# A change to a kernel

A Trainium2 kernel in raw Bass. Each change is traced through the code before it is run; then its result is given, and at the end why.

## The inputs

From the reference program:

~~~python
D_MODEL = 1024
BATCH = 1
SEQ = 256
DEPTH = 2
F32 = jnp.float32
EPS = 1e-6
NEG = -1e30
FORCE = 1e9
D_MIX = D_MODEL
D_LRU = D_MIX // 4
D_ATT = D_MIX // 2
D_CONV = D_MIX - D_LRU - D_ATT
LRU_BLOCKS = 4
LRU_BW = D_LRU // LRU_BLOCKS
LRU_CONV_W = 4
LRU_C = 8.0
HEAD_DIM = 64
N_HEADS = D_ATT // HEAD_DIM
N_KV = 2
GQA = N_HEADS // N_KV
KV_W = N_KV * HEAD_DIM
ROPE_THETA = 10000.0
CMP_LEN = 32
CMP_STRIDE = 16
CMP_HID = 256
SLC_LEN = 64
SLC_TOPN = 16
WINDOW = 512
Q_BLOCK = 128
CONV_K = 31
MOE_GROUPS = 4
MOE_EXPERTS = 4
MOE_TOPK = 2
MOE_HID = 512
IN_SIZES = [D_LRU, D_LRU, D_ATT, KV_W, KV_W, KV_W, KV_W, KV_W, KV_W, 3 * N_HEADS, 2 * D_CONV]
IN_COLS = sum(IN_SIZES)
kernel_name = 'hybrid_rglru_nsa_conformer_hmoe_adaln'
~~~

The reference program's inputs, by name, type and shape:

~~~text
x: float32 [1, 256, 1024]
c: float32 [1, 1024]
positions: int32 [1, 256]
ada_w: float32 [2, 1024, 6144]
ada_b: float32 [2, 6144]
norm1_g: float32 [2, 1024]
norm2_g: float32 [2, 1024]
w_in: float32 [2, 1024, 2328]
lru_conv_w: float32 [2, 4, 256]
lru_conv_b: float32 [2, 256]
lru_wa: float32 [2, 4, 64, 64]
lru_ba: float32 [2, 256]
lru_wx: float32 [2, 4, 64, 64]
lru_bx: float32 [2, 256]
lru_lambda: float32 [2, 256]
cmp_k_w1: float32 [2, 2048, 256]
cmp_k_w2: float32 [2, 256, 64]
cmp_v_w1: float32 [2, 2048, 256]
cmp_v_w2: float32 [2, 256, 64]
cmp_pos_k: float32 [2, 32, 64]
cmp_pos_v: float32 [2, 32, 64]
cnv_dw_w: float32 [2, 31, 256]
cnv_dw_b: float32 [2, 256]
cnv_ln_g: float32 [2, 256]
cnv_ln_b: float32 [2, 256]
out_norm_g: float32 [2, 1024]
w_out: float32 [2, 1024, 1024]
moe_rg_w: float32 [2, 1024, 4]
moe_rg_b: float32 [2, 4]
moe_re_w: float32 [2, 4, 1024, 4]
moe_re_b: float32 [2, 4, 4]
moe_w_gate: float32 [2, 4, 4, 1024, 512]
moe_w_up: float32 [2, 4, 4, 1024, 512]
moe_w_down: float32 [2, 4, 4, 512, 1024]
final_norm_g: float32 [1024]
~~~

## The kernel

This version passes the check below. Parts that the changes do not touch are left out, as marked.

~~~python
import numpy as np
import concourse.bass as bass
from concourse import mybir
from contextlib import ExitStack
P = 128
D = 1024
S = 256
TT = S // P
L = 2
KD = D // P
D_LRU, D_ATT, D_CONV = 256, 512, 256
HD, NH, NKV = 64, 8, 2
# ... lines 13 to 21 left out
CH = 512
# ... lines 23 to 26 left out
NC6 = 6 * D
# ... lines 28 to 38 left out
PARAM, NPARAM = layout([("n1g", KD), ("n2g", KD), ("adab", 4 * KD), ("lcw", 2 * LRU_W), ("lcb", 2), ("ba", 2),
# ... lines 40 to 97 left out
    def loop(self, turn, per):
        self.turn, self.per, self.start = turn, per, dict(self.n)
    def end(self, turns):
        for name, n in self.n.items():
            if n != self.start.get(name, 0):
                assert n - self.start.get(name, 0) == self.per[name], (name, n - self.start.get(name, 0))
                self.n[name] += (turns - 1) * self.per[name]
        self.turn = None
PASS_SEMS = ("act_full", "act_free", "dve_full", "dve_free", "dve_steps", "sel_ready", "ys_ready", "hi_ready",
             "lo_ready", "split_free", "operand_hi", "xg_ready")
TURNS = {"act_full": 2, "act_free": NE + 2, "dve_full": 2 + NE + 1 + 4, "dve_free": 2 + NE + NE + 1 + 4,
         "dve_steps": 6, "sel_ready": 1, "ys_ready": 1, "hi_ready": 4 * 3 * NE, "lo_ready": 4 * 3 * NE,
         "split_free": 4 * 3 * NE, "operand_hi": NE + 1, "xg_ready": 1}
TURNS["act_jobs"], TURNS["dve_jobs"] = TURNS["act_free"], TURNS["dve_free"]
SEMS = ("consts", "c_in", "x_in", "late_in", "sc_ready", "bias_row", "acc_ready", "acc_read", "modcols", "norm_root", "xn_ready",
        "conv_sum", "conv_sq", "conv_sd", "conv_ln", "conv_silu", "conv_sq2", "lru_conv", "lru_at", "lru_q",
        "lru_root", "lru_sq", "rope_ready", "gate_th", "cmp_s", "cmp_p", "s_ready", "p_ready", "pT_read",
        "o_free", "att_ss", "att_root", "att_n", "y_ready", "lg_ready", "lg_exp", "top_d", "top_exp",
        "routed", "lam_a", "lam_e", "lam_w", "lam_ln", "angle", "trig", "x_done", "act_steps", "gain_in",
        "out_ready", "stored", "pool_steps")
# ... lines 118 to 124 stand in the diff
TURN = len(GROUP) // NSLOT
def place(l, name):
    c = BEFORE[l] + (HEADS[l].index(name) if name in HEADS[l] else len(HEADS[l]) + GROUP.index(name))
    return c % NSLOT, c // NSLOT
def build(nc, d, out):
    f32, i32, f32r = mybir.dt.float32, mybir.dt.int32, mybir.dt.float32r
    ALU, ACT, X = mybir.AluOpType, mybir.ActivationFunctionType, mybir.AxisListType.X
    ctx = ExitStack()
    with ctx:
        def sb(name, shape, dt=f32):
            return ctx.enter_context(nc.sbuf_tensor(name, shape, dt))
        def sems(names, prefix=""):
            return {n: ctx.enter_context(nc.semaphore(prefix + n)) for n in names}
        ring = [sb(f"ring{i}", [P, SLOT]) for i in range(NSLOT)]
        const = sb("const", [P, NCONST])
        param = [sb(f"param{l}", [P, NPARAM]) for l in range(L)]
        x = sb("x", [P, TT, D])
        xn = sb("xn", [P, TT, D])
        hT = sb("hT", [P, KD, S])
        yT = sb("yT", [P, KD, S])
        acc = sb("acc", [P, 3, D])
        grow = sb("grow", [P, D])
# ... lines 147 to 166 left out
        wh = [sb(f"wh{i}", [P, QT], f32r) for i in range(NQ)]
        wl = [sb(f"wl{i}", [P, QT], f32r) for i in range(NQ)]
        xgh, xgl = (sb(name, [P, KD, P], f32r) for name in ("xgh", "xgl"))
        hidTh, hidTl = ([sb(f"{name}{i}", [P, FH], f32r) for i in range(2)] for name in ("hidTh", "hidTl"))
        cacc = sb("cacc", [P, 2, S])
        lamb = sb("lamb", [P, L, 6])
        ltmp = sb("ltmp", [P, L, 12])
        mx = sb("mx", [P, NH, 4])
        sums = sb("sums", [P, TT, 3, NH])
        coef = sb("coef", [P, TT, 3, NH])
        cmx = sb("cmx", [P, NH])
        we = sb("we", [P, TT, NE])
        rt = sb("rt", [P, 256])
        flag = sb("flag", [1, 2], i32)
        sel = sb("sel", [P, TT, P])
        selT = sb("selT", [P, TT, P])
        wslot = sb("wslot", [P, NE])
        gcur = sb("gcur", [P, 8])
        arena = sb("arena", [P, 3072])
        silu = [arena[:, 0:512], arena[:, 512:1024]]
# ... lines 187 to 193 stand in the diff
        otmp = hT[:, 6:8, :].rearrange("p a b -> p (a b)")
        scmp = hT[:, 4, 0:NH * NCMP]
        pcT = hT[:, 5, 0:P]
        xc, thr, thi, av = (xn[:, i // 2, 512 * (i % 2):512 * (i % 2) + 512].rearrange("p (a b) -> p a b", a=2)
                            for i in range(4))
        tv = yT[:, 2:4, :]
        cu, cth, csq = (arena[:, 512 * i:512 * (i + 1)].rearrange("p (a b) -> p a b", a=2) for i in range(3))
        crs, crs2 = arena[:, 1536:1792], arena[:, 1792:2048]
        vcT = arena[:, 2048:2304]
        glg = arena[:, 2304:2816].rearrange("p (a b) -> p a b", a=2)
        lrs = arena[:, 2816:3072]
        ropa, ropb = arena[:, 0:512], arena[:, 512:1024]
        blkG = arena[:, 0:2 * LP * NKV * NCMP].rearrange("p (v k h n) -> p v k h n", v=2, k=LP, h=NKV)
        bank = [ctx.enter_context(nc.psum_tensor(f"bank{i}", [P, 512], f32)) for i in range(8)]
        opsum = bank[6:8]
        q = sems(SEMS + PASS_SEMS)
        second = [sems(PASS_SEMS, f"second{l}_") for l in range(L)]
        loaded = [ctx.enter_context(nc.semaphore(f"loaded{i}")) for i in range(NSLOT)]
        loaded2 = [[ctx.enter_context(nc.semaphore(f"second{l}_loaded{i}")) for i in range(3)] for l in range(L)]
        def C(name, rows=P):
# ... lines 214 to 237 left out
        def _(pe):
            n = Waits()
            mm = nc.tensor.matmul
            def proj_ch(b, l, name, c0, tiles, at=0):
                w = k3(slot_of(l, name)[:, :], KD) if name != "win" else \
                    k3(slot_of(l, name)[:, 0:KD * (C_WIN[1] - C_WIN[0])], KD)
                for i in range(tiles):
                    for k in range(KD):
                        last = mm(b[:, at + i * S:at + (i + 1) * S], w[:, k, c0 + i * P:c0 + (i + 1) * P],
                                  hT[:, k, :], start=(k == 0), stop=(k == KD - 1))
                return last
            def proj_tok(b, l, name, c0, width):
                w = k3(slot_of(l, name)[:, :], KD) if name != "win" else \
                    k3(slot_of(l, name)[:, 0:KD * (C_WIN[1] - C_WIN[0])], KD)
                for t in range(TT):
                    for k in range(KD):
                        last = mm(b[:, t * width:(t + 1) * width], hT[:, k, t * P:(t + 1) * P],
                                  w[:, k, c0:c0 + width], start=(k == 0), stop=(k == KD - 1))
                return last
            def arrived(l, name):
                s, before = place(l, name)
                pe.wait_ge(loaded[s], 16 * (before + 1))
            def job(which, key, m, n, signalled):
                full, free = which + "_full", which + "_free"
                pe.wait_ge(m[free], n(free))
                if signalled:
                    n(full)
                    written[key] = full, n.n[full]
                k = n.n[free]
                drained[key] = free, k + 3
                bank_of[key] = abank(k) if which == "act" else dbank(k)
                return bank_of[key]
            def act_job(*key, m=q, n=n, signalled=True):
                return job("act", key, m, n, signalled)
            def dve_job(*key, m=q, n=n, signalled=True):
                return job("dve", key, m, n, signalled)
            def wait_drained(*key, m=q, n=n):
                pe.wait_ge(*sem_at(m, drained[key], n.turn))
            def mod_cols(l, part):
                b = dve_job("cols", l, part)
                pe.wait_ge(q["acc_ready"], n("acc_ready"))
                for k in range(KD):
                    last = mm(b[:, k:k + 1], acc[:, (6 * l + part) % 3, k:D:KD], ones[:, 0:1], start=True, stop=True)
                last.then_inc(q["dve_full"], 1)
            def mod_row(part, l):
                pe.wait_ge(q["acc_ready"], n("acc_ready"))
                pe.wait_ge(q["bias_row"], n("bias_row", 16))
                for h in range(2):
                    b = act_job("row", l, part, h)
                    last = mm(b[:, :], ones, acc[:, (6 * l + part) % 3, h * CH:(h + 1) * CH], start=True, stop=False)
                    if h:
                        last.then_inc(q["acc_read"], 1)
                    last = mm(b[:, :], C("ones", 1), brow[part][:, h * CH:(h + 1) * CH], start=False, stop=True)
                    last.then_inc(q["act_full"], 1)
            def rows_to_hT(l, norm):
                pe.wait_ge(q["xn_ready"], n("xn_ready"))
                for j in range(KD // 2):
                    b = act_job("hT", l, norm, j) if j % 2 == 0 else dve_job("hT", l, norm, j)
                    for i in range(2):
                        for t in range(TT):
                            last = nc.tensor.transpose(b[:, i * S + t * P:i * S + (t + 1) * P],
                                                       xn[:, t, 2 * j + i:D:KD], ident)
                    last.then_inc(q["act_full" if j % 2 == 0 else "dve_full"], 1)
                wait_drained("hT", l, norm, 2)
                wait_drained("hT", l, norm, 3)
            def sum_rows(b, src, last_sem):
                for ct in range(2):
                    last = mm(b[:, 0:S], ones, src[:, ct, :], start=(ct == 0), stop=(ct == 1))
# ... lines 306 to 355 left out
            def gather(m, n, l, kind):
                pe.wait_ge(m["sel_ready"], n("sel_ready"))
                for ks in GATHER:
                    ring_of, name = (dve_job, "dve_full") if ks is GATHER[-1] else (act_job, "act_full")
                    b = ring_of(kind, l, "gather", ks[0], m=m, n=n)
                    for i, k in enumerate(ks):
                        for t in range(TT):
                            last = mm(b[:, i * P:(i + 1) * P], xn[:, t, k:D:KD], sel[:, t, :],
                                      start=(t == 0), stop=(t == TT - 1))
                    last.then_inc(m[name], 1)
            def moe_pass(m, n, l, kind):
# ... lines 367 to 379 left out
                def quarter(products):
                    i = n.n.get("hi_ready", 0) % NQ
                    pe.wait_ge(m["hi_ready"], n("hi_ready"))
                    for w, part in ((wh[i], 0), (wh[i], 1), (wl[i], 0)):
                        if w is wl[i]:
                            pe.wait_ge(m["lo_ready"], n("lo_ready"))
                        for dst, left, c, start, stop in products:
                            last = mm(dst, left[part], w[:, c:c + CH], start=start and w is wh[i] and part == 0,
# ... lines 388 to 390 left out
                def up(c, e):
                    b = (adrain if c == "g" else vdrain)(c, e, signalled=False)
                    for i in range(4):
                        quarter([(b[:, :], (xgh[:, k, :], xgl[:, k, :]), (k % 2) * CH, k == 0, k == KD - 1)
# ... lines 395 to 402 left out
                def down(e):
                    wait_drained(kind, l, "hidT", e, m=m, n=n)
                    for j in range(FH // P):
                        left = tuple(part[e % 2][:, j * P:(j + 1) * P] for part in (hidTh, hidTl))
                        quarter([(opsum[h][:, :], left, h * CH, e == 0 and j == 0, e == NE - 1 and j == FH // P - 1)
# ... lines 408 to 430 left out
                for t in range(TT):
                    for h in range(2):
                        b = vdrain("scatter", t, h)
                        mm(b[:, :], selT[:, t, :], ys[:, h * CH:(h + 1) * CH], start=True, stop=True)\
                            .then_inc(m["dve_full"], 1)
            pe.wait_ge(q["consts"], 32)
            mod_cols(0, 0)
            mod_cols(0, 1)
            for l in range(L):
                rows_to_hT(l, 0)
# ... lines 441 to 462 left out
                    w = W(l, name).rearrange("p (a b) -> p a b", a=2)
                    for ct in range(2):
                        last = mm(b[:, ct * S:(ct + 1) * S], w[:, ct, :], xc[:, ct, :], start=True, stop=True)
                    last.then_inc(q["act_full"], 1)
                b = dve_job("conv_mean", l)
                pe.wait_ge(q["conv_sum"], n("conv_sum"))
                sum_rows(b, cacc, "dve_full")
                arrived(l, "win")
                proj_ch(act_job("kw", l), l, "win", 0, 1).then_inc(q["act_full"], 1)
                proj_tok(act_job("vwin", l), l, "win", P, P + 3 * NH).then_inc(q["act_full"], 1)
                used["head", l, "win"] = written["vwin", l]
                wait_drained("kw", l)
                for lo, hi in ((0, 2), (2, 4), (4, 6), (6, 7)):
                    b = dve_job("rope", l, lo)
                    mm(b[:, 0:(hi - lo) * S], C("rot"), raw[:, lo:hi, :], start=True, stop=True)\
                        .then_inc(q["dve_full"], 1)
                b = act_job("conv_sd", l)
                pe.wait_ge(q["conv_sq"], n("conv_sq"))
                sum_rows(b, csq, "act_full")
# ... lines 482 to 487 stand in the diff
                    b = act_job("kcat", l, h)
                    mm(b[:, :], dup[:, h, :], raw[:, 5:7, :], start=True, stop=True).then_inc(q["act_full"], 1)
                for h in range(NKV):
# ... lines 491 to 496 stand in the diff
                wait_drained("blk", l, 1)
                for kv, name in enumerate(("cmpk", "cmpv")):
                    b = act_job(name, l)
                    arrived(l, name)
                    w = k3(slot_of(l, name)[:, :], LP)
                    for m_ in range(2):
                        for k in range(LP):
                            last = mm(b[:, m_ * 32:m_ * 32 + NKV * NCMP], w[:, k, m_ * P:(m_ + 1) * P],
                                      blkG[:, kv, k, :, :].rearrange("p a b -> p (a b)"),
                                      start=(k == 0), stop=(k == LP - 1))
                    last.then_inc(q["act_full"], 1)
                    used["head", l, name] = written[name, l]
                wait_drained("cmpv", l)
                b = act_job("kcmp", l)
                w2 = W(l, "w2k").rearrange("p (a b) -> p a b", a=2)
                for m_ in range(2):
                    last = mm(b[:, 0:NKV * NCMP], w2[:, m_, :], hidc[:, 0, m_, :], start=(m_ == 0), stop=(m_ == 1))
                last.then_inc(q["act_full"], 1)
                b = dve_job("vcmp", l)
                w2 = W(l, "w2v").rearrange("p (a b) -> p a b", a=2)
                for h in range(NKV):
                    for m_ in range(2):
                        last = mm(b[0:NCMP, h * HD:(h + 1) * HD], hidc[:, 1, m_, h * NCMP:(h + 1) * NCMP],
                                  w2[:, m_, :], start=(m_ == 0), stop=(m_ == 1))
                last.then_inc(q["dve_full"], 1)
                b = dve_job("vblk", l)
                wait_drained("vcmp", l)
                rep = C("rep", NCMP).rearrange("p (a b) -> p a b", a=2)
# ... lines 525 to 544 stand in the diff
                    name = "out" + str(h)
                    arrived(l, name)
                    w = k3(slot_of(l, name)[:, :], KD)
                    for t in range(TT):
                        b = dve_job("out", l, h, t)
                        for k in range(KD):
                            last = mm(b[:, :], yT[:, k, t * P:(t + 1) * P], w[:, k, :],
# ... lines 552 to 562 stand in the diff
                    for k in range(KD):
                        last = mm(b[:, t * NR:(t + 1) * NR], hT[:, k, t * P:(t + 1) * P], w[:, k, :],
                                  start=(k == 0), stop=(k == KD - 1))
                last.then_inc(q["dve_full"], 1)
                b = dve_job("ranks", l)
                pe.wait_ge(q["lg_ready"], n("lg_ready"))
                oh = rt[:, 0:TT * NG].rearrange("p (t g) -> p t g", t=TT)
                mm(b[:, 0:NG], C("tri"), oh[:, 0, :], start=True, stop=True)
                mm(b[:, NG:2 * NG], ones, oh[:, 0, :], start=True, stop=False)
                mm(b[:, NG:2 * NG], C("tri"), oh[:, 1, :], start=False, stop=True)
                mm(b[:, 2 * NG:3 * NG], ones, oh[:, 0, :], start=True, stop=False)
                mm(b[:, 2 * NG:3 * NG], ones, oh[:, 1, :], start=False, stop=True).then_inc(q["dve_full"], 1)
                gather(q, n, l, "first")
                with pe.Fori(0, NG) as g:
                    n.loop(g, TURNS)
                    moe_pass(q, n, l, "loop")
                    n.end(NG)
                n("xg_ready")
                pe.wait_ge(q["routed"], l + 1)
                full = pe.value_load(flag[0:1, 0:1], min_val=0, max_val=1)
# ... lines 583 to 587 left out
        def _(act):
# ... lines 589 to 599 left out
            def evac(dst, src_cols=512, rows=P):
                b = full()
                return A(dst, b[0:rows, 0:src_cols], ACT.Copy).then_inc(q["act_free"], 1)
            def row_roots():
                for t in range(TT):
                    last = A(arena[:, t * D:(t + 1) * D], x[:, t, :], ACT.Square, accum_out=stat[:, t:t + 1])
                step(last)
                own()
                A(stat[:, 2:4], stat[:, 0:2], ACT.Sqrt, bias=C("eps"), scale=1.0 / D).then_inc(q["norm_root"], 1)
            def rows_to_hT(norm):
                act.wait_ge(q["modcols"], n("modcols"))
                for j in (0, 2):
                    b = full()
                    for i in range(2):
                        k = 2 * j + i
                        last = A(hT[:, k, :], b[:, i * S:(i + 1) * S], ACT.Identity,
                                 bias=cols[:, 2 * norm, k:k + 1], scale=amul[:, norm, k:k + 1])
                    last.then_inc(q["act_free"], 1)
# ... lines 618 to 677 left out
            for l in range(L):
# ... lines 679 to 681 left out
                rows_to_hT(0)
                if l == 0:
                    act.wait_ge(q["angle"], n("angle"))
                    A(sinT[:, :], arena[:, 0:S], ACT.Sin)
                    A(cosT[:, :], arena[:, S:2 * S], ACT.Sin).then_inc(q["trig"], 1)
# ... lines 687 to 690 left out
                evac(cu)
                b = full()
                A(cth, b[:, :], ACT.Tanh, scale=0.5).then_inc(q["act_free"], 1)
                evac(xlp[:, :, LRU_W - 1:])
                b = full()
                A(glg, b[:, :], ACT.Gelu_apprx_tanh).then_inc(q["act_free"], 1)
                evac(raw[:, 0:2, :])
                evac(raw[:, 2:4, :])
                evac(raw[:, 4:6, :])
                evac(vcT, S)
                evac(vslc[:, :, :], TT * P)
                for i, dst in enumerate((thr, thi)):
                    b = full()
                    for ct in range(2):
                        last = A(dst[:, ct, :], b[:, ct * S:(ct + 1) * S], ACT.Tanh,
                                 bias=lamb[:, l, 2 + 2 * i + ct:3 + 2 * i + ct], scale=0.5)
                    last.then_inc(q["act_free"], 1)
                own_drain()
                for ct in range(2):
                    A(av[:, ct, :], thr[:, ct, :], ACT.Exp, bias=lamb[:, l, ct:ct + 1], scale=lamb[:, l, ct:ct + 1])
                for ct in range(2):
                    last = A(tv[:, ct, :], thr[:, ct, :], ACT.Tanh, bias=lamb[:, l, ct:ct + 1],
                             scale=lamb[:, l, ct:ct + 1])
# ... lines 714 to 719 stand in the diff
                act.wait_ge(q["lru_q"], n("lru_q"))
                A(thr, thr, ACT.Sqrt, scale=-1.0).then_inc(q["lru_root"], 1)
                b = full()
# ... lines 723 to 728 stand in the diff
                for ct in range(2):
                    last = A(cacc[:, ct, :], cacc[:, ct, :], ACT.Silu, bias=W(l, "lnb")[:, ct:ct + 1],
                             scale=W(l, "lng")[:, ct:ct + 1])
# ... lines 732 to 746 stand in the diff
                    A(scmp, scmp, ACT.Exp, scale=HD ** -0.5).then_inc(q["cmp_p"], 1)
                    for i in range(NH + 2):
                        if i < NH:
                            act.wait_ge(q["s_ready"], n("s_ready"))
                            for ty in range(2):
                                seg = sp[i % 3][:, ty * S:ty * S + w]
                                last = A(seg, seg, ACT.Exp, bias=mx[:, i, 2 + ty:3 + ty],
                                         accum_out=sums[:, t, 1 + ty, i:i + 1])
                            last.then_inc(q["p_ready"], 1)
                        if i == 1:
                            evac(pcT[0:NH * NCMP, :], P, NH * NCMP)
                        if i >= 2 and i % 2 == 0:
                            h = (l * TT + t) * NH + i - 2
                            if h >= 3:
                                act.wait_ge(q["pT_read"], h - 2)
                            evac(pT[(i - 2) % 3][:, 0:2 * w], 2 * w)
                for t in range(TT):
                    act.wait_ge(q["att_ss"], n("att_ss"))
                    A(astat[:, t, 1:2], astat[:, t, 0:1], ACT.Sqrt, bias=C("eps"), scale=1.0 / D_ATT)\
                        .then_inc(q["att_root"], 1)
                act.dma_start(brow[5], d["ada_b"][l:l + 1, 5 * D:6 * D]).then_inc(q["bias_row"], 16)
                act.wait_ge(q["x_done"], n("x_done"))
                row_roots()
                rows_to_hT(1)
                evac(grow[:, 0:CH])
                evac(grow[:, CH:D])
# ... lines 773 to 795 left out
            act.wait_ge(*sem_at(q, written["cols", L - 1, 4]))
# ... lines 797 to 800 left out
        def _(vec):
# ... lines 802 to 809 left out
            def do(ins, name="dve_steps"):
                step(ins, name)
                own(name)
# ... lines 813 to 823 left out
            def modulation(part):
                for h in range(2):
                    name = "ada" + str(2 * part + h)
# ... lines 827 to 829 left out
                    dst = acc[:, part, h * CH:(h + 1) * CH]
                    do(ts(dst, w[:, 0, :], sc[:, 0:1], None, ALU.mult))
                    for k in range(1, KD):
                        sig = "acc_ready" if h and k == KD - 1 else "dve_steps"
                        do(V.scalar_tensor_tensor(dst, w[:, k, :], sc[:, k:k + 1], dst, ALU.mult, ALU.add), sig)
                    used["head", 0, name] = (sig, made.n[sig])
            def mod_cols(l, col):
                b = full()
                do(V.tensor_tensor(cols[:, col, :], b[:, 0:KD], W(l, "adab")[:, col * KD:(col + 1) * KD], ALU.add), "dve_free")
            def gain_cols(l, norm, name):
                do(V.scalar_tensor_tensor(amul[:, norm, :], cols[:, 2 * norm + 1, :], 1.0, W(l, name),
                                          ALU.add, ALU.mult), "modcols")
            def normalize_rows():
                wait("norm_root")
                do(V.reciprocal(stat[:, 4:6], stat[:, 2:4]))
                for t in range(TT):
                    do(ts(xn[:, t, :], x[:, t, :], stat[:, 4 + t:5 + t], None, ALU.mult),
                       "xn_ready" if t == TT - 1 else "dve_steps")
            def rows_to_hT(norm):
                for j in (1, 3):
                    b = full()
                    for i in range(2):
                        k = 2 * j + i
                        step(ts(hT[:, k, :], b[:, i * S:(i + 1) * S], amul[:, norm, k:k + 1],
                                cols[:, 2 * norm, k:k + 1], ALU.mult, ALU.add), "dve_free" if i else "dve_steps")
# ... lines 855 to 908 left out
            def select_tokens():
                do(ts(gcur[:, 1:3], gsel, gcur[:, 0:1], None, ALU.is_equal))
                do(V.tensor_tensor(gcur[:, 3:5], gcur[:, 1:3], own1, ALU.mult))
                for t in range(TT):
                    do(ts(sel[:, t, :], C("iota"), gcur[:, 3 + t:4 + t], None, ALU.is_equal),
                       "sel_ready" if t == TT - 1 else "dve_steps")
# ... lines 915 to 922 left out
                def do(ins, name="dve_steps"):
                    step(ins, name)
                    vec.wait_ge(m[name], made.now(name))
# ... lines 926 to 935 left out
            def moe_pass(m, n, made, l, kind):
# ... lines 937 to 972 left out
                if kind == "loop":
                    do(ts(gcur[:, 0:1], gcur[:, 0:1], 1.0, None, ALU.add))
                    do(ts(gcur[:, 1:3], gsel, gcur[:, 0:1], None, ALU.is_equal))
                    do(V.tensor_tensor(gcur[:, 3:5], gcur[:, 1:3], own1, ALU.mult))
                    for t in range(TT):
                        step(ts(sel[:, t, :], C("iota"), gcur[:, 3 + t:4 + t], None, ALU.is_equal),
# ... lines 979 to 994 left out
                for h in range(2):
                    step(V.tensor_tensor(ys[:, h * CH:(h + 1) * CH], opsum[h][:, :],
                                         grow[:, h * CH:(h + 1) * CH], ALU.mult), "ys_ready" if h else "dve_steps")
                for t in range(TT):
                    for h in range(2):
                        b = full()
                        dst = x[:, t, h * CH:(h + 1) * CH]
# ... lines 1002 to 1005 left out
            def tables():
                vec.wait_ge(q["late_in"], 16 * L)
# ... lines 1008 to 1012 left out
                ang, rnd, r2 = arena[:, 0:S], arena[:, 2 * S:3 * S], arena[:, S:2 * S]
# ... lines 1014 to 1017 left out
                for part in (C1, C2, C3):
                    do(V.scalar_tensor_tensor(ang, rnd, -part, ang, ALU.mult, ALU.add))
# ... lines 1020 to 1024 left out
                for l in range(L):
                    do(V.scalar_tensor_tensor(ltmp[:, l, 0:2], W(l, "lam"), -1.0, W(l, "lam"), ALU.mult, ALU.max), "lam_a" if l == L - 1 else "dve_steps")
# ... lines 1027 to 1037 left out
                for l in range(L):
# ... lines 1039 to 1051 left out
            mod_cols(0, 0)
            mod_cols(0, 1)
            gain_cols(0, 0, "n1g")
            for l in range(L):
                if l:
                    normalize_rows()
                rows_to_hT(0)
# ... lines 1059 to 1115 left out
                wait_drained("conv_sd", l)
                do(V.reciprocal(crs, crs))
                do(V.tensor_tensor(cacc[:, :, :], cacc[:, :, :], crs.unsqueeze(1).to_broadcast([P, 2, S]),
                                   ALU.mult), "conv_ln")
                gn = W(l, "gn")
                wait_drained("lru_rms", l)
                do(V.reciprocal(lrs, lrs))
                for ct in range(2):
                    do(V.scalar_tensor_tensor(yT[:, ct, :], xc[:, ct, :], gn[:, ct:ct + 1], lrs,
                                              ALU.mult, ALU.mult), "y_ready" if ct else "dve_steps")
                for h in range(NKV):
                    b = full()
                    for kv in range(2):
                        src = b[:, kv * S:(kv + 1) * S].rearrange("p (m s r) -> p m s r", s=CMP_STRIDE // 2, r=2)
                        pos = W(l, "posk" if kv == 0 else "posv")
                        for r in range(2):
                            lo, hi = r * HD, (r + 1) * HD
                            for a in range(2):
                                step(V.tensor_tensor(
                                    blkG[lo:hi, kv, 8 * a:8 * a + 8, h, :],
# ... lines 1136 to 1141 stand in the diff
                do(ts(gates[:, :, :, :], gates[:, :, :, :], 0.5, 0.5, ALU.mult, ALU.add))
                wait_drained("conv_rms", l)
                do(V.reciprocal(crs2, crs2))
                for ct in range(2):
                    do(V.scalar_tensor_tensor(yT[:, 6 + ct, :], cacc[:, ct, :], gn[:, 6 + ct:7 + ct], crs2,
                                              ALU.mult, ALU.mult), "y_ready" if ct else "dve_steps")
                b = full()
                do(V.tensor_copy(vcmp[:, :, :], b[0:NCMP, 0:NKV * HD].rearrange("p (a b) -> p a b", a=NKV)),
                   "dve_free")
                b = full()
# ... lines 1152 to 1160 stand in the diff
                    do(ts(oatt[t], oatt[t], astat[:, t, 2:3], None, ALU.mult), "att_n")
                for t in range(TT):
# ... lines 1163 to 1170 stand in the diff
                        b = full()
# ... lines 1172 to 1177 stand in the diff
                    return rt[:, lo:lo + TT * NG].rearrange("p (t g) -> p t g", t=TT)
                def tv2(lo):
                    return rt[:, lo:lo + TT]
                def bc(ap):
                    return ap.unsqueeze(2).to_broadcast([P, TT, NG])
                def row4(name):
                    return C(name).unsqueeze(1).to_broadcast([P, TT, NG])
                def first_max(scores, top, onehot, scratch, index):
                    do(V.tensor_reduce(top, scores, X, ALU.max))
                    do(V.tensor_tensor(scratch, scores, bc(top), ALU.is_ge))
# ... lines 1188 to 1196 stand in the diff
                                   W(l, "rb").unsqueeze(1).to_broadcast([P, TT, NR]), ALU.add), "dve_free")
                first_max(lg[:, :, 0:NG], tv2(48), tg(0), tg(50), gsel)
                do(V.tensor_tensor(tg(50), lg[:, :, 0:NG], bc(tv2(48)), ALU.subtract))
                do(V.tensor_copy(tg(180), tg(0)), "lg_ready")
                prod = rt[:, 80:112].rearrange("p (t g e) -> p t g e", t=TT, g=NG)
                for t in range(TT):
                    do(V.tensor_tensor(prod[:, t, :, :], lg[:, t, NG:].rearrange("p (g e) -> p g e", g=NG),
                                       tg(0)[:, t, :].unsqueeze(2).to_broadcast([P, NG, NE]), ALU.mult))
                    do(V.tensor_reduce(tg(72)[:, t, :], prod[:, t, :, :].rearrange("p g e -> p e g"), X, ALU.add))
                first_max(tg(72), tv2(112), tg(114), tg(188), tv2(196))
                do(V.scalar_tensor_tensor(tg(122), tg(114), NEG, tg(72), ALU.mult, ALU.add))
                first_max(tg(122), tv2(130), tg(132), tg(188), tv2(196))
                do(V.tensor_tensor(tv2(140), tv2(130), tv2(112), ALU.subtract), "top_d")
                b = full()
# ... lines 1211 to 1216 stand in the diff
                do(V.tensor_reduce(rt[:, 169:170], rt[:, 160:164], X, ALU.add))
                do(V.tensor_copy(flag[:, :], rt[0:1, 168:170]), "routed")
                wait("lg_exp")
                do(V.tensor_reduce(tv2(68), tg(60), X, ALU.add))
                do(V.reciprocal(tv2(170), tv2(68)))
                wait("top_exp")
                do(ts(tv2(144), tv2(142), 1.0, None, ALU.add))
                do(V.reciprocal(tv2(146), tv2(144)))
                do(V.tensor_tensor(tv2(148), tv2(142), tv2(146), ALU.mult))
                do(V.tensor_tensor(tg(114), tg(114), bc(tv2(146)), ALU.mult))
# ... lines 1227 to 1234 stand in the diff
                gather(q, n, made, l, "first")
                with vec.Fori(0, NG) as g:
                    n.loop(g, TURNS)
                    made.loop(g, TURNS)
                    moe_pass(q, n, made, l, "loop")
                    n.end(NG)
                    made.end(NG)
                more = vec.value_load(flag[0:1, 0:1], min_val=0, max_val=1)
                with vec.If(more > 0):
                    m2, made2 = second[l], Waits()
                    credits(m2)
                    made2("dve_free", 3)
                    def do2(ins, name="dve_steps"):
                        ins.then_inc(m2[name], 1)
                        vec.wait_ge(m2[name], made2(name))
                    do2(V.tensor_copy(gcur[:, 0:1], rt[:, 169:170]))
                    do2(ts(own1, own1, -float(P), None, ALU.add))
                    do2(ts(gcur[:, 1:3], gsel, gcur[:, 0:1], None, ALU.is_equal))
                    do2(V.tensor_tensor(gcur[:, 3:5], gcur[:, 1:3], own1, ALU.mult))
                    for t in range(TT):
                        do2(ts(sel[:, t, :], C("iota"), gcur[:, 3 + t:4 + t], None, ALU.is_equal),
# ... lines 1256 to 1259 left out
                do(V.memset(gcur[:, 0:1], 0.0), "x_done")
# ... lines 1261 to 1263 left out
            for t in range(TT):
                do(V.scalar_tensor_tensor(xn[:, t, :], x[:, t, :], stat[:, 4 + t:5 + t], acc[:, 1, :],
                                          ALU.mult, ALU.mult), "out_ready")
        @block.gpsimd
        def _(pool):
            made = Waits()
            made("acc_ready", 2)
            def do(ins, name="pool_steps"):
                ins.then_inc(q[name], 1)
                pool.wait_ge(q[name], made(name))
            def modulation(l, part, names, last_use):
                pool.wait_ge(*last_use)
                for h, (ring_l, name) in enumerate(names):
# ... lines 1277 to 1280 left out
                    do(add(w, w, sc[:, :].unsqueeze(2).to_broadcast([P, KD, CH]), ALU.mult))
                    do(add(w[:, 0:4, :], w[:, 0:4, :], w[:, 4:8, :], ALU.add))
                    do(add(w[:, 0:2, :], w[:, 0:2, :], w[:, 2:4, :], ALU.add))
                    sig = "acc_ready" if h else "pool_steps"
                    do(add(acc[:, (6 * l + part) % 3, h * CH:(h + 1) * CH], w[:, 0, :], w[:, 1, :], ALU.add), sig)
                    used["head", ring_l, name] = (sig, made.n[sig])
            pool.wait_ge(q["sc_ready"], 1)
            for l in range(L):
                for part in range(2, 6):
                    last_use = {2: ("acc_read", 2 * l), 3: written["cols", l, 0], 4: written["cols", l, 1],
                                5: ("acc_read", 2 * l + 1)}[part]
                    if part == 2 and l == 0:
                        last_use = ("sc_ready", 1)
                    modulation(l, part, [(l, "ada" + str(2 * part + h)) for h in range(2)], sem_at(q, last_use))
                if l < L - 1:
                    for part in range(2):
                        modulation(l + 1, part, [(l, "next" + str(2 * part + h)) for h in range(2)],
                                   sem_at(q, written["cols", l, 3 + part]))
        @block.sync
        def _(sync):
            def source(l, name):
# ... lines 1302 to 1304 left out
                if kind == "ada":
                    c = CH * int(name[3:])
                    return d["ada_w"][l].rearrange("(p k) n -> p k n", k=KD)[:, :, c:c + CH]
# ... lines 1308 to 1310 left out
                if kind == "out":
                    c = CH * int(name[3:])
                    return d["w_out"][l].rearrange("(k p) n -> p k n", p=P)[:, :, c:c + CH]
# ... lines 1314 to 1332 left out
            for l in range(1, L):
                sync.dma_start(param[l][:, :], d["params"][l]).then_inc(q["late_in"], 16)
            first, rest = GROUP[:NSLOT], GROUP[NSLOT:]
            for l in range(L):
# ... lines 1337 to 1370 left out
            for t in range(TT):
                sync.wait_ge(q["out_ready"], t + 1)
                sync.dma_start(out[0, t * P:(t + 1) * P, :], xn[:, t, :]).then_inc(q["stored"], 16)
            sync.wait_ge(q["stored"], 16 * TT)
INS = ("moe_w_gate", "moe_w_up", "moe_w_down", "ada_w", "ada_b", "w_in", "w_out", "cmp_k_w1", "cmp_v_w1", "x")
def kernel(**inputs):
# ... lines 1377 to 1384 left out
    params = np.zeros((L, P, NPARAM), np.float32)
    for l in range(L):
# ... lines 1387 to 1390 left out
        put("n2g", dcol(a["norm2_g"][l]))
        put("adab", np.concatenate([dcol(a["ada_b"][l, i * D:(i + 1) * D]) for i in (0, 1, 3, 4)], 1))
# ... lines 1393 to 1412 left out
        rw = np.concatenate([a["moe_rg_w"][l], a["moe_re_w"][l].transpose(1, 0, 2).reshape(D, NG * NE)], 1)
# ... lines 1414 to 1422 left out
    arrays["final_norm_g"] = np.ascontiguousarray(np.broadcast_to(a["final_norm_g"], (P, D)))
# ... lines 1424 to 1429 left out
    out = nc.dram_tensor("out", (1, S, D), mybir.dt.float32, kind="ExternalOutput").ap()
# ... lines 1431 to 1433 left out
~~~

## The check

Each version is built for the chip and then run in the instruction-level simulator with its race detector on. The run must end, and the outputs must be finite and agree with the reference within bounds. A version can fail by a data race, a semaphore race, a deadlock, NaN or inf, wrong values, a read of memory that it has not written, or a refusal by the build. The simulator fills memory that was never written with NaN and refuses most reads of bytes that still belong to an earlier tile.

## Change 1, to the kernel above

~~~diff
--- before.py
+++ after.py
@@ -118,7 +118,7 @@
 OWN = ("conv", "ada4", "lru", "ada5", "q", "kv", "win", "ada6", "ada7", "cmpk", "cmpv", "ada8", "ada9", "ada10",
        "ada11")
 HEADS = [(("ada0", "ada1", "ada2", "ada3") if l == 0 else ()) + OWN +
-         (("next0", "next1", "out0", "out1", "next2", "next3") if l < L - 1 else ("out0", "out1")) for l in range(L)]
+         (("next0", "next1", "next2", "next3", "out0", "out1") if l < L - 1 else ("out0", "out1")) for l in range(L)]
 GATHER = ((0, 1, 2), (3, 4, 5), (6, 7))
 GROUP = ("g0", "u0", "g1", "u1", "d0", "g2", "u2", "d1", "g3", "u3", "d2", "d3")
 BEFORE = [sum(len(HEADS[i]) + NG * len(GROUP) for i in range(l)) for l in range(L)]
@@ -187,7 +187,7 @@
         hid = [arena[:, 1024:1536], arena[:, 1536:2048]]
         xg = arena[:, 2048:3072].rearrange("p (k c) -> p k c", c=P)
         ys = raw[:, 0:4, :].rearrange("p a b -> p (a b)")
-        brow = {2: xn[0:1, 1, :], 5: arena[0:1, 2 * D:3 * D]}
+        brow = {2: hT[0:1, 0:4, :].rearrange("p a b -> p (a b)"), 5: arena[0:1, 2 * D:3 * D]}
         sp = [arena[:, 512 * i:512 * (i + 1)] for i in range(3)]
         pT = [arena[:, 1536 + 512 * i:2048 + 512 * i] for i in range(3)]
         oatt = [hT[:, 2 * t:2 * t + 2, :].rearrange("p a b -> p (a b)") for t in range(TT)]
@@ -482,6 +482,7 @@
                 b = act_job("lru_rms", l)
                 pe.wait_ge(q["lru_sq"], n("lru_sq"))
                 sum_rows(b, thr, "act_full")
+                mod_row(2, l)
                 pe.wait_ge(q["rope_ready"], n("rope_ready"))
                 dup = C("dup").rearrange("p (a b) -> p a b", a=2)
                 for h in range(NKV):
@@ -491,6 +492,7 @@
                     b = dve_job("blk", l, h)
                     mm(b[:, 0:S], dup[:, h, :], raw[:, 4, :], start=True, stop=True)
                     mm(b[:, S:2 * S], dup[:, h, :], vcT, start=True, stop=True).then_inc(q["dve_full"], 1)
+                mod_cols(l, 3)
                 b = act_job("conv_rms", l)
                 pe.wait_ge(q["conv_sq2"], n("conv_sq2"))
                 sum_rows(b, csq, "act_full")
@@ -525,20 +527,18 @@
                 for h in range(NKV):
                     last = mm(b[0:NH * NCMP, 0:HD], rep[:, h, :], vcmp[:, h, :], start=(h == 0), stop=(h == NKV - 1))
                 last.then_inc(q["dve_full"], 1)
-                mod_row(2, l)
-                mod_cols(l, 3)
                 wait_drained("kcmp", l)
                 wait_drained("kcat", l, 1)
                 wait_drained("vblk", l)
                 for t in range(TT):
                     attention(l, t)
+                mod_cols(l, 4)
                 for t in range(TT):
                     b = dve_job("attT", l, t)
                     pe.wait_ge(q["att_n"], n("att_n"))
                     for j in range(D_ATT // P):
                         last = nc.tensor.transpose(b[:, j * P:(j + 1) * P], oatt[t][:, j * P:(j + 1) * P], ident)
                     last.then_inc(q["dve_full"], 1)
-                mod_cols(l, 4)
                 pe.wait_ge(q["y_ready"], n("y_ready", 2))
                 wait_drained("attT", l, 1)
                 for h in range(2):
@@ -552,11 +552,11 @@
                                       start=(k == 0), stop=(k == KD - 1))
                         last.then_inc(q["dve_full"], 1)
                     used["head", l, name] = written["out", l, h, TT - 1]
-                rows_to_hT(l, 1)
-                mod_row(5, l)
                 if l < L - 1:
                     mod_cols(l + 1, 0)
                     mod_cols(l + 1, 1)
+                rows_to_hT(l, 1)
+                mod_row(5, l)
                 b = dve_job("logits", l)
                 w = W(l, "rw").rearrange("p (k n) -> p k n", k=KD)
                 for t in range(TT):
@@ -714,6 +714,7 @@
                 last.then_inc(q["lru_at"], 1)
                 evac(raw[:, 6, :], S)
                 evac(vwin[:, :, :], TT * (P + 3 * NH))
+                act.dma_start(brow[2], d["ada_b"][l:l + 1, 2 * D:3 * D]).then_inc(q["bias_row"], 16)
                 own_drain()
                 A(gates[:, :, :, :].rearrange("p t h j -> p t (h j)"), vwin[:, :, P:], ACT.Tanh, scale=0.5)\
                     .then_inc(q["gate_th"], 1)
@@ -723,6 +724,8 @@
                 A(crs, b[:, 0:S], ACT.Sqrt, bias=C("eps"), scale=1.0 / D_CONV).then_inc(q["act_free"], 1)
                 b = full()
                 A(lrs, b[:, 0:S], ACT.Sqrt, bias=C("eps"), scale=1.0 / D_LRU).then_inc(q["act_free"], 1)
+                evac(grow[:, 0:CH])
+                evac(grow[:, CH:D])
                 evac(kcat[:, 0, :, :])
                 evac(kcat[:, 1, :, :])
                 act.wait_ge(q["conv_ln"], n("conv_ln"))
@@ -732,15 +735,11 @@
                 last.then_inc(q["conv_silu"], 1)
                 b = full()
                 A(crs2, b[:, 0:S], ACT.Sqrt, bias=C("eps"), scale=1.0 / D_CONV).then_inc(q["act_free"], 1)
-                act.wait_ge(q["y_ready"], 2 * l + 1)
-                act.dma_start(brow[2], d["ada_b"][l:l + 1, 2 * D:3 * D]).then_inc(q["bias_row"], 16)
                 for kv in range(2):
                     b = full()
                     A(hidc[:, kv, :, :], b[:, 0:64].rearrange("p (a b) -> p a b", a=2)[:, :, 0:NKV * NCMP],
                       ACT.Gelu_apprx_tanh).then_inc(q["act_free"], 1)
                 evac(kcmp[:, :], NKV * NCMP)
-                evac(grow[:, 0:CH])
-                evac(grow[:, CH:D])
                 for t in range(TT):
                     w = (t + 1) * P
                     act.wait_ge(q["cmp_s"], n("cmp_s"))
@@ -1136,6 +1135,7 @@
                                     src[lo:hi, a:a + NCMP, :, r].rearrange("p n s -> p s n"),
                                     pos[lo:hi, 8 * a:8 * a + 8].unsqueeze(2).to_broadcast([HD, 8, NCMP]), ALU.add),
                                      "dve_free" if kv and r and a else "dve_steps")
+                mod_cols(l, 2)
                 wait("conv_silu")
                 do(V.tensor_tensor(csq, cacc[:, :, :], cacc[:, :, :], ALU.mult), "conv_sq2")
                 wait("gate_th")
@@ -1152,9 +1152,10 @@
                 R = NH * NCMP
                 do(V.tensor_tensor(vblk[:, :, :], b[0:R, 0:HD].unsqueeze(1).to_broadcast([R, NH, HD]),
                                    C("blk", R).unsqueeze(2).to_broadcast([R, NH, HD]), ALU.mult), "dve_free")
-                mod_cols(l, 2)
                 for t in range(TT):
                     attention(l, t)
+                mod_cols(l, 3)
+                gain_cols(l, 1, "n2g")
                 for t in range(TT):
                     wait("att_root")
                     do(V.reciprocal(astat[:, t, 2:3], astat[:, t, 1:2]))
@@ -1163,8 +1164,6 @@
                     b = full()
                     do(V.tensor_tensor(yT[:, 2:6, t * P:(t + 1) * P], b[:, :].rearrange("p (a b) -> p a b", a=4),
                                        gn[:, 2:6].unsqueeze(2).to_broadcast([P, 4, P]), ALU.mult), "dve_free")
-                mod_cols(l, 3)
-                gain_cols(l, 1, "n2g")
                 wait_drained("row", l, 2, 1)
                 for h in range(2):
                     for t in range(TT):
@@ -1172,6 +1171,9 @@
                         dst = x[:, t, h * CH:(h + 1) * CH]
                         do(V.tensor_tensor(ropa, b[:, :], grow[:, h * CH:(h + 1) * CH], ALU.mult), "dve_free")
                         do(V.tensor_tensor(dst, dst, ropa, ALU.add), "x_done" if h and t else "dve_steps")
+                if l < L - 1:
+                    mod_cols(l + 1, 0)
+                    mod_cols(l + 1, 1)
                 normalize_rows()
                 rows_to_hT(1)
                 def tg(lo):
@@ -1188,9 +1190,6 @@
                     do(V.scalar_tensor_tensor(scratch, scratch, -1000.0, row4("gfar"), ALU.mult, ALU.add))
                     do(V.tensor_reduce(index, scratch, X, ALU.min))
                     do(V.tensor_tensor(onehot, row4("gidx"), bc(index), ALU.is_equal))
-                if l < L - 1:
-                    mod_cols(l + 1, 0)
-                    mod_cols(l + 1, 1)
                 lg = rt[:, 8:8 + TT * NR].rearrange("p (t n) -> p t n", t=TT)
                 b = full()
                 do(V.tensor_tensor(lg, b[:, 0:TT * NR].rearrange("p (t n) -> p t n", t=TT),
@@ -1211,6 +1210,8 @@
                 do(V.tensor_tensor(tg(150), b[:, 0:2 * NG].rearrange("p (t g) -> p t g", t=TT), tg(0), ALU.mult))
                 do(V.tensor_reduce(own1, tg(150), X, ALU.add))
                 do(ts(own1, own1, 1.0, None, ALU.add))
+                do(V.memset(gcur[:, 0:1], 0.0))
+                select_tokens()
                 do(ts(rt[:, 164:168], b[:, 2 * NG:3 * NG], float(P), None, ALU.is_gt), "dve_free")
                 do(V.tensor_reduce(rt[:, 168:169], rt[:, 164:168], X, ALU.max))
                 do(V.tensor_tensor(rt[:, 160:164], rt[:, 164:168], C("gidx"), ALU.mult))
@@ -1227,8 +1228,6 @@
                 do(V.tensor_tensor(tg(132), tg(132), bc(tv2(148)), ALU.mult))
                 do(V.tensor_tensor(tg(114), tg(114), tg(132), ALU.add))
                 do(V.tensor_tensor(we[:, :, :], tg(114), bc(tv2(170)), ALU.mult))
-                do(V.memset(gcur[:, 0:1], 0.0))
-                select_tokens()
                 wait_drained("row", l, 5, 1)
                 if l < L - 1:
                     gain_cols(l + 1, 0, "n1g")
~~~

### Trace

1. Hunks in order.
   - HEADS: layer 0 loads next2, next3 ahead of out0, out1 in the ring.
   - `brow[2]`: moves from xn row 0 to `hT[0:1, 0:4, :]`, 1024 floats.
   - PE: `mod_row(2)` goes after lru_rms, `mod_cols(l,3)` after blk, `mod_cols(l,4)` before attT; `mod_cols(l+1,0/1)` goes ahead of `rows_to_hT(l,1)` and `mod_row(5,l)`.
   - ACT: the bias DMA follows the vwin evacuation and loses its y_ready wait; the grow evacuations follow lrs.
   - DVE: the mod_cols calls and gain_cols move to match; `select_tokens` moves up among the ranks operations.

2. Do DVE bank jobs still pair? PE issues blk, cols 3, then later cols 4 after attention, attT, out, cols(l+1). DVE consumes blk, `mod_cols(l, 2)`, attention, `mod_cols(l, 3)`, attT, out, `mod_cols(l + 1, 0)`, `(l + 1, 1)`. Column 2 is part 3 and column 3 is part 4, so they pair. ACT jobs run conv_sd, lru_rms, row, row, kcat on both sides.

3. Does the bias DMA overwrite hT while PE reads it? PE's last projection is `proj_tok(act_job("vwin", l), ...)`, whose last matmul signals act_full. ACT evacuates vwin, which needs that signal, before `act.dma_start(brow[2], ...)`. The Trainium skill (TensorE) says matmuls complete in program order, so the earlier projections are finished. Closed.

4. Who next writes hT rows 0 to 3? oatt covers them; scmp uses row 4, pcT row 5, otmp 6:8. PE issues `mod_row(2, l)` before blk, vcmp and vblk. DVE consumes those jobs before `attention`, and their signals follow the row matmuls on PE. The bias read precedes any oatt write.

5. Does grow change too early? Its reader in the previous layer is the ys multiply; layer 1's hT evacuation waits on modcols and its PE transposes wait on xn_ready, both signalled by DVE later than that multiply. Closed.

6. Does the early `select_tokens` lack an input? own1 and gsel are made before it by waited DVE steps, and gcur[0] is cleared just before. sel_ready simply rises earlier; gather still follows ranks on PE. Closed.

7. Does the acc_ready count match the part that is read? Each use does `pe.wait_ge(q["acc_ready"], n("acc_ready"))`, one more per use. The producers signal once per part: DVE for parts 0, 1 (values 1, 2), then the pool in order 2, 3, 4, 5, next part 0, next part 1 (values 3 to 8).
   PE order in layer 0 now: cols(0,0)=1, cols(0,1)=2, row 2=3, cols 3=4, cols 4=5, cols(1,0)=6, cols(1,1)=7, row 5=8. The first five agree. cols(1,0) waits for 6, which is part 5's signal, though it reads acc slot 6%3=0, completed at 7. cols(1,1) waits for 7 and reads slot 7%3=1, completed at 8. Row 5 needs only 6 and over-waits harmlessly.

8. Can the ring supply the missing order? Positions in layer 0: next0 19, next1 20, next2 21, next3 22, out0 23, out1 24. If a slot reload follows the use NSLOT positions earlier, then with NSLOT 3 out0 follows next1's use (acc_ready 7) and out1 follows next2's use, a pool_steps value. PE waits for both arrivals, which would cover cols(1,0). For cols(1,1), next3's final add into `acc[:, 1, 512:1024]` remains uncovered. NSLOT's line and the reload loop are left out. NSLOT 2 would make out1 follow next3's use and close it; NSLOT 4 covers only next1. `loaded2` has three entries, which points to at least three slots.

9. Does other traffic cover it? The pool's next part 1 waits for `written["cols", l, 4]`, which orders its writes after an old read and not before the new read. `acc[:, ..., k:D:KD]` spans both halves. No printed DVE or ACT operation waits for the pool's signal at 8. The pool write and the PE read are thus unordered.

10. Could a hang come first? Part 5 needs acc_read from row 2, now earlier; next part 0 needs cols 3 and next part 1 needs cols 4, both before out on PE. The out loads behind next2/3 therefore proceed; no cycle appears.

11. Forecast: the matmuls of cols(1,1) read acc slot 1 after a wait one short, against the pool's write of the upper half. With the race detector on this would be reported as a data race ahead of any wrong value. The residual doubt is the hidden NSLOT.

Verdict before the run: it fails with a data race (chance of passing: 10 in 100).

### Result

The version failed with a data race.

~~~text
RaceCondition: Single-core race (core 0)
READ(acc) without proper synchronization with prior op WRITE(acc) which is Pool instruction #49, but this READ is only synchronized with Pool instructions through #45.
Prior Instruction I-7428 :  PL TensorTensor wait:S[pool_steps]>=38 out=[dt.float32@acc_set+1024:[[3072, 128], [1, 512]]] in=[dt.float32@ring1_set:[[4096, 128], [1, 512]], dt.float32@ring1_set+512:[[4096, 128], [1, 512]]] op=AluOpType.add  update:S[pool_steps]++1
Current Instruction I-701 :  PE Matmult wait:S[acc_ready]>=7 out=[dt.float32@bank4_set:[[512, 128], [1, 1]]] in=[dt.float32@const_set+128:[[1442, 128], [1, 1]], dt.float32@acc_set+1024:[[3072, 128], [8, 128]]] start_tensor_calc=True stop_tensor_calc=True tile_size=(128, 128) tile_position=(0, 0) 
~~~

## Trying a fix

Step 7 found this: the PE Matmult waiting `acc_ready`>=7 is `mod_cols(1, 1)`, reading slot 1 at `acc_set+1024`, while Pool #49 belongs to the part signalled at 8. Each wait must name its own part's count, `6 * l + part + 1`; `mod_cols(1, 0)` and `mod_row` need the same.

~~~diff
--- before.py
+++ after.py
@@ -276,10 +276,10 @@
             def mod_cols(l, part):
                 b = dve_job("cols", l, part)
-                pe.wait_ge(q["acc_ready"], n("acc_ready"))
+                pe.wait_ge(q["acc_ready"], 6 * l + part + 1)
                 for k in range(KD):
                     last = mm(b[:, k:k + 1], acc[:, (6 * l + part) % 3, k:D:KD], ones[:, 0:1], start=True, stop=True)
                 last.then_inc(q["dve_full"], 1)
             def mod_row(part, l):
-                pe.wait_ge(q["acc_ready"], n("acc_ready"))
+                pe.wait_ge(q["acc_ready"], 6 * l + part + 1)
                 pe.wait_ge(q["bias_row"], n("bias_row", 16))
                 for h in range(2):
~~~

The next layer's columns now wait for 7 and 8, and row 5 for 6, so every read follows both halves of its part. The stronger wait could hang, but next2 and next3 load before out0, and the pool needs only `cols(0, 4)`, issued before the attT transposes. Layer 1 keeps its counts 9 to 12. The moved `hT` bias row or left-out lines may still hide a second fault; that risk seems modest. Chance of passing: 83 in 100.

The patched version passed the check.

The pass confirms that waits named by part order the reads and bring no hang here; the patched version was not run on a chip. It cures the fault and gives up no part of the change. No run tested the `mod_row` hunk alone. The forecast's "the pool needs only `cols(0, 4)`" is false: part 5 also waits for row 2's `acc_read`, and next part 0 for `cols(0, 3)`. PE issues both before `cols(0, 4)`, so the conclusion that no hang follows stands.

## Why change 1 failed

By itself, a wait for at least a count proves a part complete only if the count is that part's place in the producers' order or a later one. Here DVE's two parts come first and the pool's fixed order sets the rest. Before the change row 5 came ahead of both next-layer columns, so PE's count of uses matched that order. The Trainium skill (architecture) says engines run in parallel and synchronize only through semaphores, so a chip could read stale columns too; not run.

The trace in hindsight. Step 7 decided it: uses 6, 7, 8 against signals 7, 8, 6.

Step 11 is false on the pair: "the pool's write of the upper half". The message names `acc_set+1024` with 512 columns, the lower half, written by next2. The upper half is equally unordered by the printed code, but is not the reported pair.

Steps 8 and 9 leaned on left-out lines, NSLOT and the reload loop. By the printed `place`, position 21 on ring1 excludes NSLOT 3, the case step 8 worked through to cover next2. It fits 4, where out1's slot likely follows next1 only; that would also cover cols(1,0), whose own wait of 6 was short as well. The failure rules out the covering case of NSLOT 2. No hang came first, as step 10 held; the patched version corrects both short waits.

Step 5 is false in one clause, "both signalled by DVE later than that multiply". DVE runs `gain_cols(l + 1, 0, "n1g")`, which signals modcols for the next layer, before `gather` and the passes that hold the ys multiply. Of the two, xn_ready alone comes later than the multiply, and step 5's conclusion rests on it.

To carry over. When consumers that wait on a running count of one shared semaphore are reordered, make each use wait for at least the count at which its own data is complete in the producers' order, unless another wait already orders the two. Include both halves where only the last one signals.
